# A change to a kernel

A Trainium2 kernel in raw Bass. Each change is traced through the code before it is run; then its result is given, and at the end why.

## The inputs

From the reference program:

~~~python
D_MODEL = 1024
BATCH = 1
SEQ = 256
DEPTH = 2
DEC_BATCH = 8
DEC_SEQ = 16
PAST_LEN = 128
CHUNK = 64
N_META = 16
MIX_WIDTH = D_MODEL
ATTN_WIDTH = MIX_WIDTH // 2
POOL_WIDTH = MIX_WIDTH - ATTN_WIDTH
HEAD_DIM = 64
N_HEADS = ATTN_WIDTH // (2 * HEAD_DIM)
POOL_WINDOWS = (2, 4, 8, 16)
N_POOL_GROUPS = len(POOL_WINDOWS)
POOL_GROUP_WIDTH = POOL_WIDTH // N_POOL_GROUPS
POOL_STATE = max(POOL_WINDOWS) - 1
IN_COLS = 3 * ATTN_WIDTH + POOL_WIDTH
N_EXPERTS = 16
N_EXPERT_GROUPS = 4
EXPERTS_PER_GROUP = N_EXPERTS // N_EXPERT_GROUPS
TOP_K = 2
D_EXPERT = D_MODEL // 2
Q_BLOCK = 128
ALPHA = (2 * DEPTH) ** 0.25
BETA = (8 * DEPTH) ** -0.25
LN_EPS = 1e-5
kernel_name = 'hybrid_stream_diffattn_pool_grouped_moe'
_drawn_inputs = setup_inputs
def setup_inputs(seed: int = 0) -> dict:
    key = jax.random.key(seed)
    ks = jax.random.split(key, 24)
    f32 = jnp.float32
    def nrm(k, shape, scale):
        return jax.random.normal(k, shape, f32) * scale
    v_col_scale = jnp.ones((IN_COLS,), f32).at[2 * ATTN_WIDTH:3 * ATTN_WIDTH].set(BETA)
    return {
        'x_prompt': nrm(ks[0], (BATCH, SEQ, D_MODEL), 1.0),
        'x_sample': nrm(ks[1], (DEC_BATCH, DEC_SEQ, D_MODEL), 1.0),
        'cache_k': nrm(ks[2], (DEPTH, DEC_BATCH, PAST_LEN, N_HEADS, 2 * HEAD_DIM), 1.0),
        'cache_v': nrm(ks[3], (DEPTH, DEC_BATCH, PAST_LEN, N_HEADS, 2 * HEAD_DIM), BETA),
        'state_pool': nrm(ks[4], (DEPTH, DEC_BATCH, POOL_STATE, POOL_WIDTH), 1.0),
        'meta_tokens': nrm(ks[5], (N_META, D_MODEL), 1.0),
        'ln_in_g': 1.0 + nrm(ks[6], (D_MODEL,), 0.05),
        'ln_in_b': nrm(ks[7], (D_MODEL,), 0.02),
        'w_in': nrm(ks[8], (DEPTH, D_MODEL, IN_COLS), D_MODEL ** -0.5) * v_col_scale,
        'lambda_qk': nrm(ks[9], (DEPTH, 4, HEAD_DIM), 0.1),
        'subln_w': 1.0 + nrm(ks[10], (DEPTH, 2 * HEAD_DIM), 0.05),
        'w_pool': nrm(ks[11], (DEPTH, N_POOL_GROUPS, POOL_GROUP_WIDTH, POOL_GROUP_WIDTH), POOL_GROUP_WIDTH ** -0.5),
        'pool_scale': 1.0 + nrm(ks[12], (DEPTH, POOL_WIDTH), 0.1),
        'w_out': nrm(ks[13], (DEPTH, MIX_WIDTH, D_MODEL), MIX_WIDTH ** -0.5 * BETA),
        'ln1_g': 1.0 + nrm(ks[14], (DEPTH, D_MODEL), 0.05),
        'ln1_b': nrm(ks[15], (DEPTH, D_MODEL), 0.02),
        'router_w': nrm(ks[16], (D_MODEL, N_EXPERTS), D_MODEL ** -0.5),
        'router_b': nrm(ks[17], (N_EXPERTS,), 0.01),
        'w_gate': nrm(ks[18], (DEPTH, N_EXPERTS, D_MODEL, D_EXPERT), D_MODEL ** -0.5),
        'w_up': nrm(ks[19], (DEPTH, N_EXPERTS, D_MODEL, D_EXPERT), D_MODEL ** -0.5),
        'w_down': nrm(ks[20], (DEPTH, N_EXPERTS, D_EXPERT, D_MODEL), D_EXPERT ** -0.5 * BETA),
        'ln2_g': 1.0 + nrm(ks[21], (DEPTH, D_MODEL), 0.05),
        'ln2_b': nrm(ks[22], (DEPTH, D_MODEL), 0.02),
    }
def setup_inputs(seed=0):
    import zlib
    import numpy as np
    out = dict(_drawn_inputs(seed))
    spreads = {}
    factors = {}
    for name, (base, spread) in spreads.items():
        noise = np.random.default_rng([zlib.crc32(name.encode()), seed]).standard_normal(out[name].shape)
        drawn = base * np.exp(spread * noise) if base else spread * noise
        out[name] = __import__('jax').numpy.asarray(drawn.astype(out[name].dtype))
    for name, factor in factors.items():
        out[name] = (out[name] * factor).astype(out[name].dtype)
    return out
~~~

## The kernel

This version passes the check below. Parts that the changes do not touch are left out, as marked.

~~~python
from contextlib import ExitStack
import numpy as np
import concourse.bass as bass
from concourse import mybir
F32 = mybir.dt.float32
F32R = mybir.dt.float32r
I32 = mybir.dt.int32
U32 = mybir.dt.uint32
ALU = mybir.AluOpType
ACT = mybir.ActivationFunctionType
X = mybir.AxisListType.X
DEPTH, D, NMETA, SEQ, DB, DS, PAST = 2, 1024, 16, 256, 8, 16, 128
P = 128
KT = D // P
# ... lines 15 to 20 stand in the diff
NE, NG, EPG = 16, 4, 4
DE = 512
ALPHA = float((2 * DEPTH) ** 0.25)
EPS = 1e-5
STATE = 15
WINDOWS = (2, 4, 8, 16)
SLOTS = 6
CH = 4096
GROUP = (3, 2, 1, 0)
# ... lines 30 to 36 left out
NORMS = 4
C_ID, C_LN, C_HALF, C_EARLY = 0, 128, 128 + 16 * NORMS, 130 + 16 * NORMS
C_TRI = C_EARLY
# ... lines 40 to 42 left out
C_SUB, C_SCALE, C_RW, C_RB, C_END = (C_POOL + n for n in (64, 66, 74, 202, 218))
def columns(v):
    return v.reshape(-1, P).T
def table(inputs):
# ... lines 47 to 53 left out
    scale = np.asarray(inputs["pool_scale"]).reshape(DEPTH, NG, P)[:, list(GROUP)]
# ... lines 55 to 86 left out
def tiles_of(l):
    return range(4) if l + 1 < DEPTH else range(3)
# ... lines 89 to 101 left out
CHUNK_ORDER = [m for j in range(-1, 11) for m in CHUNKS_AT[j]]
# ... lines 103 to 126 left out
def program(nc, t, o):
    ctx = ExitStack()
    with ctx:
        start = {}
        def sb(name, shape, dt=F32):
            out = ctx.enter_context(nc.sbuf_tensor(name, shape, dt))
            start[name] = nc.sbuf_base - 4 * int(np.prod(shape[1:]))
            return out
        def rounded(name, base, first, n):
            return nc.alloc_sbuf_tensor_at(name, [P, n], F32R, offset=start[base] + 4 * first)
        def sem(name):
            return ctx.enter_context(nc.semaphore(name))
# ... lines 139 to 145 stand in the diff
        N = sb("N", [P, 4885])
        DD = sb("DD", [P, 4 * NTOK])
        qz = sb("qz", [P, HEADS, DB // 2, 2, 2 * DS])
        wpool = sb("wpool", [P, 4, P])
        cols = sb("cols", [P, DEPTH])
        lam = sb("lam", [P, 8])
        stats = sb("stats", [P, 4, 16])
        gates = sb("gates", [P, 4, 2])
        idx = sb("idx", [P, 2, NE], U32)
        more_rounds = sb("more_rounds", [1, 1], I32)
        ident, tri, ones = (CT[:, c:c + P] for c in (C_ID, C_TRI, C_ONE))
        qT, kT = (QK[:, HEADS * NTOK * i:HEADS * NTOK * (i + 1)].rearrange("p (h n) -> p h n", h=HEADS)
# ... lines 158 to 165 left out
        V = M[:, 4416:6464].rearrange("p (t n) -> p t n", t=4)
# ... lines 167 to 195 left out
        counts = N[:, 0:16]
        seat0 = N[:, 788:1300].rearrange("p (t s) -> p t s", t=4)
        where8 = sb("where8", [P, 8], U32)
        rwg, rwb = sb("rwg", [P, KT, NE]), sb("rwb", [P, KT, NE])
        rw_sum, rw_all = sb("rw_sum", [P, 2, NE]), sb("rw_all", [P, 2, NE])
        offset, lgt, mean_rstd = sb("offset", [P, NE]), sb("lgt", [P, NE]), sb("mean_rstd", [P, 4])
        rw = CT[:, C_RW:C_RW + KT * NE].rearrange("p (k e) -> p k e", k=KT)
        rb_ = CT[:, C_RB:C_RB + NE]
        xg = [M[:, 1024 * i:1024 * i + 1024] for i in range(2)]
        x_hi = [rounded(f"x_hi{i}", "M", 2048 + 1024 * i, 1024) for i in range(2)]
        x_lo = [rounded("x_lo0", "N", 3840, 1024), rounded("x_lo1", "DD", 0, 1024)]
        w_hi = [rounded(f"w_hi{i}", buf, at, SUB) for i, (buf, at) in
# ... lines 208 to 219 stand in the diff
        h_hi_end, h_lo_end = rounded("h_hi_end", "M", 2048, 512), rounded("h_lo_end", "M", 2560, 512)
        ob = [M[:, 4096 + 1024 * i:5120 + 1024 * i] for i in range(2)]
        hid = M[:, 6144:6656]
        gb = M[:, 4160:6208].rearrange("p (k n) -> p k n", k=2)
        gb_two = M[:, 0:2048].rearrange("p (k n) -> p k n", k=2)
        END = DEPTH - 1
        seat_gate = N[:, 400:416]
        at_two = N[:, 416:432].rearrange("p (t k e) -> p t k e", t=4, k=2)
        at_end = N[:, 432:440].rearrange("p (t e) -> p t e", t=4)
        spread = rounded("spread", "N", 440, 2 * NTOK)[:, :].rearrange("p (e n) -> p e n", e=2)
        seat_end = [N[:, 1300 + 512 * e:1812 + 512 * e].rearrange("p (t s) -> p t s", t=4) for e in range(2)]
        ob_hi = [rounded(f"ob_hi{i}", "M", 4096 + 1024 * i, 1024) for i in range(2)]
# ... lines 232 to 234 left out
        TURN_BANKS = [(4, 7), (2, 3), (5, 6), (1, 1)]
# ... lines 236 to 246 left out
        early_in, consts_in, lq_in, gb_in = sem("early_in"), sem("consts_in"), sem("lq_in"), sem("gb_in")
# ... lines 248 to 251 left out
        ln_var, ln_rstd, z_done, h_done = sem("ln_var"), sem("ln_rstd"), sem("z_done"), sem("h_done")
# ... lines 253 to 256 left out
        ft_lo = [sem(f"ft_lo{l}") for l in range(DEPTH)]
        proj_ps, proj_sb, qz_done = sem("proj_ps"), sem("proj_sb"), sem("qz_done")
# ... lines 259 to 280 left out
        h_scaled, mean_done = sem("h_scaled"), sem("mean_done")
        zeros_set, ys_zero = sem("zeros_set"), sem("ys_zero")
        share_ps, share_in = sem("share_ps"), sem("share_in")
        end_hi, h_turned, first_kept = sem("end_hi"), sem("h_turned"), sem("first_kept")
        half_end, end_lo = sem("half_end"), sem("end_lo")
        y_in = [sem(f"y_in{i}") for i in range(4)]
        comb = sem("combined")
        y_out = sem("y_out")
        rank_moved = sem("rank_moved")
        last_mean = sem("last_mean")
        seat0_done, shared = sem("seat0_done"), sem("shared")
        xt_half_ps, xt_half_hi, xt_half_lo = sem("xt_half_ps"), sem("xt_half_hi"), sem("xt_half_lo")
# ... lines 293 to 298 stand in the diff
        OUT_SLOT = (0, 2)
        DENSE = [2, 1, 2, 1, 0, 0]
        def dense_use(s, l, rb):
            return DENSE[s] * l + PAIRS * rb
        def round_use(s, l, rb, r):
            return DENSE[s] * (l + 1) + PAIRS * (rb + r)
        def w_chunk(m):
            h, c = m // 4, m % 4
            lo = w_lo[:, h * CH:(h + 1) * CH]
            return (a.rearrange("p (k n) -> p k n", k=KT)[:, :, c * P:(c + 1) * P] for a in (ring[:, h, :], lo))
        def first_column(l, m):
            return NMETA if m % 4 == Q_ and l + 1 == DEPTH else 0
        def wp(n):
            return wp_hi[n % 4][:, :].rearrange("p (k e) -> p k e", k=KT)
# ... lines 313 to 328 left out
        def xo(what):
            k, c = XO[what]
            hi = XOq[:, k, c] if what == "heads01" else XOhi[:, k, c]
# ... lines 332 to 335 left out
        def xo_rows(k, j):
            c = slice(TC[j], TC[j] + TN[j])
            lo = OTlo[:, k, c] if k < HEADS else D4lo[:, k - HEADS, c]
# ... lines 339 to 343 left out
        def order(q):
            return (0, 1, 3, 2) if q == 0 else tuple(tiles_of((q - 1) // 2))
        def ln_count(q, n):
            return sum(len(order(p)) for p in range(q)) + n + 1
# ... lines 348 to 352 left out
        LN2 = [2, 4]
        TURNED = [0, 4, 8, 8]
        DVE_TURNS = 4
        def sum_count(l, n):
            return sum(len(order(LN2[m])) for m in range(l)) + n + 1
# ... lines 358 to 363 left out
        def turn_rows(n, half, rows):
            at = turn_at(n, 4 * half)
# ... lines 366 to 372 left out
        def _(sp):
            def load(s, view):
                n = view.shape[-1]
                sp.dma_start(ring[:, s, :].rearrange("p (k n) -> p k n", n=n), view).then_inc(landed[s], 16)
# ... lines 377 to 427 left out
            sp.dma_start(H[:, 0, :], t["x_prompt"][0, 0:P, :]).then_inc(x_in[0], 16)
            sp.dma_start(H[:, 1, :], t["x_prompt"][0, P:2 * P, :]).then_inc(x_in[1], 16)
            sp.dma_start(H[0:NMETA, 3, :], t["meta_tokens"]).then_inc(x_in[3], 16)
            sp.dma_start(H[:, 2, :], t["x_sample"].rearrange("b t n -> (b t) n")).then_inc(x_in[2], 16)
            for l in range(DEPTH):
# ... lines 433 to 435 left out
                for s in (1, 3, 2) if l > 0 else range(4):
                    load_in(l, s, more if l > 0 else 0, rb)
                    if l == 0 and s == 0:
                        for k, row in ((0, t["ln_in_g"]), (1, t["ln_in_b"])):
                            sp.dma_start(gb[:, k, :], row.partition_broadcast(P)).then_inc(gb_in, 16)
# ... lines 441 to 443 left out
                        sp.dma_start(CT[:, C_EARLY:C_END], t["table"][:, C_EARLY:C_END]).then_inc(consts_in, 16)
                for half, s in enumerate(OUT_SLOT):
                    sp.wait_ge(proj_ps, 16 * l + 1 + max(POS[4 * s + c] for c in range(4)))
                    load(s, t["w_out"][l, :, 512 * half:512 * half + 512].rearrange("(k p) n -> p k n", p=P))
                    if l == 0:
                        if half == 0:
                            sp.wait_ge(zeros_set, 1)
                        sp.dma_start(ys[half][0:768, :].rearrange("(a p) n -> p a n", p=64),
                                     zeros.unsqueeze(1).broadcast_to([64, 12, D])).then_inc(ys_zero, 16)
                        sp.dma_start(ys[half][768:2 * NTOK, :], zeros[0:32]).then_inc(ys_zero, 16)
# ... lines 454 to 466 left out
                for k, row in ((0, t["ln2_g"][l]), (1, t["ln2_b"][l])):
                    sp.dma_start(gb_two[:, k, :], row.partition_broadcast(P)).then_inc(gb_in, 16)
            for j in tiles_of(DEPTH - 1):
                dst = o["y_prompt"][0, P * j:P * (j + 1), :] if j < 2 else o["y_sample"].rearrange("b t n -> (b t) n")
                sp.wait_ge(h_done, ln_count(LN2[-1], j))
                sp.dma_start(dst, H[:, j, :]).then_inc(y_out, 16)
            sp.wait_ge(y_out, 48)
        @block.tensor
        def _(pe):
            def chunk(s, use):
                pe.wait_ge(landed[s], 16 * (use + 1))
            def turn_z(n):
# ... lines 479 to 483 left out
                for ks in (range(DVE_TURNS), range(DVE_TURNS, KT)):
                    for k in ks:
                        bank, at = turned_at(0, n, k)
# ... lines 487 to 489 left out
            def turn_sum(l, n):
# ... lines 491 to 494 left out
                pe.wait_ge(hx_act, TURNED[q] + n)
                for ks in (range(DVE_TURNS), range(DVE_TURNS, KT)):
                    for k in ks:
                        bank, at = turned_at(q, n, k)
                        mm = pe.transpose(PS[:, bank, at:at + TN[j]], H[0:TN[j], j, k * P:(k + 1) * P],
                                          ident[0:TN[j], 0:TN[j]])
# ... lines 501 to 513 stand in the diff
                pe.wait_ge(hx_dve, TURNED[q] + n + 1)
                pe.wait_ge(hx_act, TURNED[q] + n + 1)
                if n >= 1:
                    pe.wait_ge(ex_done, 4 * l + n)
                for k in range(KT):
                    mm = pe.matmul(PS[0:TN[j], 4, 0:NE], FT[:, k, TC[j]:TC[j] + TN[j]], rwg[:, k, :], start=(k == 0),
                                   stop=(k == KT - 1))
# ... lines 521 to 561 left out
            def term(n, a, b, c, start=False, stop=False):
                for k in range(KT):
                    mm = pe.matmul(PS[:, n % 2, c], a[:, k, :], b[:, k, c], start=(start and k == 0),
                                   stop=(stop and k == KT - 1))
                return mm
            def first_two(l):
                if l > 0:
# ... lines 569 to 574 stand in the diff
                early, late, whole = slice(0, TC[2]), slice(TC[2], NTOK), slice(0, NTOK)
                hi = [wp(n) for n in range(2)]
                lo = [list(w_chunk(CHUNK_ORDER[n]))[1] for n in range(2)]
                pe.wait_ge(ft_hi, 4 * l + 3)
                pe.wait_ge(wp_hi_done, 16 * l + 1)
                term(0, hi[0], FThi, early, start=True)
                pe.wait_ge(wp_lo_done, 16 * l + 1)
                term(0, lo[0], FThi, early)
                pe.wait_ge(ft_lo[l], 3)
                term(0, hi[0], FTlo, early, stop=True)
                pe.wait_ge(wp_hi_done, 16 * l + 2)
                pe.wait_ge(ft_hi, 4 * l + 4)
                term(1, hi[1], FThi, whole, start=True)
                pe.wait_ge(wp_lo_done, 16 * l + 2)
                term(1, lo[1], FThi, whole)
                term(0, hi[0], FThi, late, start=True)
                term(0, lo[0], FThi, late)
                pe.wait_ge(ft_lo[l], 4)
                term(0, hi[0], FTlo, late, stop=True).then_inc(proj_ps, 1)
                term(1, hi[1], FTlo, whole, stop=True).then_inc(proj_ps, 1)
            def proj(l, m):
# ... lines 596 to 607 stand in the diff
                pe.wait_ge(state_in, 16 * (l + 1))
                for g in range(4):
                    mm = pe.transpose(PS[:, bank, g * 120:(g + 1) * 120], spin[0:120, g * P:(g + 1) * P],
                                      ident[0:120, 0:120])
                mm.then_inc(task_ps, 1)
            def rows_turned(l, kind, h):
                bank = task_bank(l, TASK[l][kind, h])
                c, src = {"v": (V_, vT), "u": (U_, D4[:, h, :])}[kind]
                pe.wait_ge(proj_sb, 16 * l + POS[chunk_of(c, h)] + 1)
                for y, x in enumerate((1, 2) if kind == "u" else range(4)):
                    mm = pe.transpose(PS[0:TN[x], bank, y * P:(y + 1) * P], src[:, TC[x]:TC[x] + TN[x]], ident)
                mm.then_inc(task_ps, 1)
            def pooled(l, g):
# ... lines 621 to 628 left out
                pe.matmul(PS[:, bank, 0:NTOK], wpool[:, g, :], D4[:, g, :], start=True, stop=True).then_inc(task_ps, 1)
            def scores(l, i):
# ... lines 631 to 633 left out
                if kind == "frames0":
                    pe.wait_ge(proj_sb, 16 * l + POS[chunk_of(K_, h)] + 1)
# ... lines 636 to 718 left out
            def out_part(l, n, ks, halves=(0, 1), first=False, last=False):
                j = order(LN1[l])[n]
                for k in ks:
                    hi, lo = xo_rows(k, j)
# ... lines 723 to 730 left out
            def out_early(l, j):
                if j == 11:
                    pe.wait_ge(proj_sb, 16 * (l + 1))
# ... lines 734 to 801 left out
            def first_x(l, n):
                tiles = order(LN1[l])
                j = tiles[n]
                pe.wait_ge(h_done, ln_count(LN1[l], n))
# ... lines 806 to 845 left out
            def moe_round(l, rb, r, seated):
# ... lines 847 to 856 left out
                def up_half(i, par, n, js, by_halves=False):
                    E = 16 * (rb + r) + 2 * i + par
                    for j in js:
                        lo = quarter(3 * par + n, j)[1]
# ... lines 861 to 895 left out
                def down(i, par, first, js=range(4), hidden=(h_hi, h_lo), bank=5):
# ... lines 897 to 905 left out
                    for j in js:
                        lo = quarter(5 if par == 0 else 2, j)[1]
# ... lines 908 to 920 left out
                def down_end(E, bank):
                    for half in range(2):
                        e = slice(half * 512, (half + 1) * 512)
                        for j in (2, 3):
                            lo = quarter(2, j)[1]
# ... lines 926 to 1015 left out
            for l in range(DEPTH):
# ... lines 1017 to 1023 left out
                with pe.If(more > 0):
                    pe.wait_ge(sum_kept[l], len(tiles_of(l)))
# ... lines 1026 to 1036 left out
        def _(dve):
# ... lines 1038 to 1046 left out
            def ln_front(q, j):
# ... lines 1048 to 1053 left out
                dve.tensor_scalar(st[:, 14:15], st[:, 13:14], EPS, None, ALU.add).then_inc(ln_var, 1)
            def ln_z(n):
# ... lines 1056 to 1058 left out
                dve.wait_ge(ln_rstd, n + 1)
# ... lines 1060 to 1063 left out
            def ln_h_gain(q, n, out):
                j = order(q)[n]
                if n == 0:
                    dve.wait_ge(gb_in, 32 * (q + 1))
                return did(dve.scalar_tensor_tensor(out, H[0:TN[j], j, :], stats[0:TN[j], j, 12:13],
                                                    gb[0:TN[j], 0, :], ALU.subtract, ALU.mult))
            def ln_h_shift(q, n, src, gained_at):
                j = order(q)[n]
                after(gained_at)
                dve.scalar_tensor_tensor(H[0:TN[j], j, :], src, stats[0:TN[j], j, 15:16], gb[0:TN[j], 1, :], ALU.mult,
                                         ALU.add).then_inc(h_done, 1)
            def turned_h(n):
# ... lines 1076 to 1079 left out
                for k in range(DVE_TURNS):
                    c = C_LN + k
                    bank, at = turned_at(0, n, k)
# ... lines 1083 to 1110 left out
            def ft_rest(q, n):
# ... lines 1112 to 1114 left out
                dve.tensor_tensor(FTlo[:, :, c], FT[:, :, c], FThi[:, :, c].bitcast(F32), ALU.subtract
                                  ).then_inc(ft_lo[0], 1)
            def w_split(l, n):
                w, lo = w_chunk(CHUNK_ORDER[n])
                dve.wait_ge(wp_hi_done, 16 * l + n + 1)
                dve.tensor_tensor(lo, w, wp(n).bitcast(F32), ALU.subtract).then_inc(wp_lo_done, 1)
            def wo_split(l, half, quarter):
                w, hi, lo = wo(half, quarter)
                dve.wait_ge(wo_hi_done, wo_count(l, half, quarter))
                dve.tensor_tensor(lo, w, hi.bitcast(F32), ALU.subtract).then_inc(wo_lo_done, 1)
            def front(l, i):
# ... lines 1126 to 1131 left out
                if kind == "meta":
# ... lines 1133 to 1137 left out
                    dve.tensor_tensor(xm, xm, mx.unsqueeze(2).broadcast_to([NMETA, 8, NMETA]),
                                      ALU.subtract).then_inc(score_max, 1)
# ... lines 1140 to 1207 left out
            def qz_filled(l, h):
                dve.wait_ge(proj_sb, 16 * l + POS[chunk_of(Q_, h)] + 1)
# ... lines 1210 to 1213 left out
            def choose(l, n, offset_at, placed_at):
# ... lines 1215 to 1245 left out
                dve.tensor_tensor(mask[p, j, :], oh[p, j, 0, :], oh[p, j, 1, :], ALU.add).then_inc(mask_done, 1)
# ... lines 1247 to 1274 left out
            def index(rb, r, bank):
                dve.wait_ge(idx_ps, rb + r + 1)
                dve.tensor_scalar(idx[:, :, :], PS[:, bank, 0:2 * NE].rearrange("p (k e) -> p k e", k=2), FAR, None,
                                  ALU.add).then_inc(idx_ready, 1)
                return dve.tensor_copy(seat_gate, PS[:, bank, 2 * NE:3 * NE])
            def last_share(l, partial):
                dve.wait_ge(share_ps, l + 1)
                after(partial)
                dve.tensor_tensor(seat_gate, seat_gate, PS[:, 5, 0:NE], ALU.add).then_inc(share_in, 1)
# ... lines 1284 to 1304 left out
            def moe_round(l, rb, r, seated):
# ... lines 1306 to 1319 left out
                def split_up(i, par, n, js):
                    E = 16 * (rb + r) + 2 * i + par
                    for j in js:
                        w, lo = quarter(3 * par + n, j)
                        dve.wait_ge(up_hi, 8 * E + 4 * n + j + 1)
                        dve.tensor_tensor(lo, w, w_hi[j][:, :].bitcast(F32), ALU.subtract).then_inc(up_lo, 1)
                def split_down(i, par, js):
                    E = 16 * (rb + r) + 2 * i + par
                    for j in js:
                        w, lo = quarter(5 if par == 0 else 2, j)
# ... lines 1330 to 1348 left out
                def first_rest():
                    dve.wait_ge(end_hi, 3 * l + 1)
                    dve.scalar_tensor_tensor(ob_lo[0][:, :].rearrange("p (b n) -> p b n", b=2), PS[:, 5:7, :],
                                             seat_gate[:, NE - 2:NE - 1],
                                             ob_hi[0][:, :].bitcast(F32).rearrange("p (b n) -> p b n", b=2),
                                             ALU.mult, ALU.subtract).then_inc(o_sb, 1)
                def last_rest(half):
                    c = slice(512 * half, 512 * half + 512)
                    dve.wait_ge(end_hi, 3 * l + 2 + half)
                    dve.scalar_tensor_tensor(ob_lo[1][:, c], PS[:, half, :], seat_gate[:, NE - 1:NE],
                                             ob_hi[1][:, c].bitcast(F32), ALU.mult, ALU.subtract).then_inc(end_lo, 1)
# ... lines 1360 to 1447 left out
            def sum_added(l, n, accum_out):
                j = order(LN2[l])[n]
                bank = SUM_BANKS[n]
                dve.wait_ge(sum_ps, sum_count(l, n))
                dve.wait_ge(y_in[j], 32 * (l + 1))
                h = H[0:TN[j], j, :].rearrange("p (b n) -> p b n", b=2)
                return dve.scalar_tensor_tensor(h, PS[0:TN[j], bank:bank + 2, :], 1.0, h, ALU.mult,
                                                ALU.add, accum_out=accum_out)
            def mean_taken(l, n):
                j = order(LN2[l])[n]
                st = stats[0:TN[j], j, :]
                c = did(sum_added(l, n, st[:, 12:13]))
# ... lines 1460 to 1465 stand in the diff
                if n == 0:
                    dve.wait_ge(gb_in, 32 * (LN2[l] + 1))
                dve.wait_ge(mean_done, sum_count(l, n))
                return did(dve.scalar_tensor_tensor(gained_rows[n % 2][p], H[p, j, :], stats[p, j, 13:14],
                                                    gb_two[p, 0, :], ALU.add, ALU.mult))
            def shifted(l, n, c):
                j = order(LN2[l])[n]
                p = slice(0, TN[j])
                after(c)
                dve.wait_ge(ln_rstd, ln_count(LN2[l], n))
                dve.scalar_tensor_tensor(H[p, j, :], gained_rows[n % 2][p], stats[p, j, 15:16], gb_two[p, 1, :],
                                         ALU.mult, ALU.add).then_inc(h_done, 1)
            def turned_rest(l, n):
# ... lines 1479 to 1485 left out
                last.then_inc(ft_lo[l + 1], 1)
            def other_rounds(l, rb, R):
# ... lines 1488 to 1492 left out
                dve.wait_ge(sum_kept[l], len(tiles_of(l)))
# ... lines 1494 to 1496 left out
                dve.wait_ge(rest_in[l], 32 * len(tiles_of(l)))
                dve.memset(PS[:, :, :], 0.0).then_inc(sum_kept[l], 1)
                dve.wait_ge(sum_kept[l], len(tiles_of(l)) + 1)
            def closing(l):
                if l + 1 == DEPTH:
                    for n in range(len(tiles_of(l))):
                        mean_taken(l, n)
                    gain_at = gained(l, 0)
                    for n in range(len(tiles_of(l))):
                        shifted(l, n, gain_at)
                        if n + 1 < len(tiles_of(l)):
# ... lines 1508 to 1530 stand in the diff
            for n, j in enumerate(order(0)):
                dve.wait_ge(x_in[j], 16)
                ln_front(0, j)
                if n >= 1:
                    ln_z(n - 1)
                if n >= 2:
# ... lines 1537 to 1539 left out
            w_split(0, 0)
# ... lines 1541 to 1566 left out
            for l in range(DEPTH):
# ... lines 1568 to 1591 left out
                for n, j in enumerate(tiles):
# ... lines 1593 to 1616 left out
                    dve.wait_ge(ln_rstd, ln_count(q, n))
# ... lines 1618 to 1633 left out
                rb = rb + R
        @block.scalar
        def _(act):
            def load_gb(q, g, b):
                for k, row in ((0, g), (1, b)):
                    act.dma_start(gb[:, k, :], row.partition_broadcast(P)).then_inc(gb_in, 16)
            def load_ck(l, h):
# ... lines 1641 to 1651 stand in the diff
                act.wait_ge(hx_ps, 2 * (TURNED[q] + n) + 2)
                bank, _ = turned_at(q, n, DVE_TURNS)
                act.activation(FT[:, DVE_TURNS:KT, TC[j]:TC[j] + TN[j]],
                               PS[:, bank, :].rearrange("p (k n) -> p k n", k=KT - DVE_TURNS)[:, :, 0:TN[j]], ACT.Copy
                               ).then_inc(hx_act, 1)
            def turned_h(n):
                j = order(0)[n]
                act.wait_ge(hx_ps, 2 * n + 2)
                for k in range(DVE_TURNS, KT):
                    c = C_LN + k
                    bank, at = turned_at(0, n, k)
# ... lines 1663 to 1665 left out
            def ft_split(q, n):
# ... lines 1667 to 1670 left out
                act.activation(FThi[:, :, c], FT[:, :, c], ACT.Copy).then_inc(ft_hi, 1)
            def w_split(l, rb, n):
                m = CHUNK_ORDER[n]
                h = m // 4
                if all(POS[4 * h + c] >= n for c in range(4)):
                    act.wait_ge(landed[h], 16 * (dense_use(h, l, rb) + 1))
                if n >= 4:
                    act.wait_ge(proj_ps, 16 * l + n - 3)
                act.activation(wp(n), list(w_chunk(m))[0], ACT.Copy).then_inc(wp_hi_done, 1)
            def squared_rows(l, n):
                j = order(LN2[l])[n]
                p = slice(0, TN[j])
                act.wait_ge(mean_done, sum_count(l, n))
                if n >= 1:
                    act.wait_ge(ln_var, ln_count(LN2[l], n - 1))
                act.activation(square_rows[p], H[p, j, :], ACT.Square, bias=stats[p, j, 13:14], accum_out=stats[p, j, 14:15]).then_inc(ln_var, 1)
            def squared_last(l, j):
                p = slice(0, TN[j])
# ... lines 1689 to 1694 stand in the diff
                act.wait_ge(h_turned, 4 * l + n + 1)
                for half, bank in enumerate(TURN_BANKS[n]):
                    k = slice(4 * half, 4 * half + 4)
                    last = act.activation(FThi[:, k, c], turn_rows(n, half, TN[j]),
                                          ACT.Copy)
                last.then_inc(ft_hi, 1)
            def proj(l, m):
                h, c, n = m // 4, m % 4, POS[m]
                act.wait_ge(proj_ps, 16 * l + n + 1)
                if c == V_ and h > 0:
# ... lines 1705 to 1711 stand in the diff
                return 4 + i % 2, emptied(l, i)[1]
            def state_kept(l):
                bank, _ = task(l, "state", 0)
                act.activation(stT, PS[:, bank, 0:480].rearrange("p (g n) -> p g n", g=4),
                               ACT.Copy).then_inc(task_act, 1)
            def k_rows(l, heads):
                for h in heads:
# ... lines 1719 to 1721 left out
                    act.activation(kout[:, 0:3, c], PS[:, bank, 0:384].rearrange("p (t e) -> p t e", t=3), ACT.Copy)
                    act.activation(kmeta[:, c], PS[0:NMETA, bank, 384:512], ACT.Copy).then_inc(k_kept, 1)
# ... lines 1724 to 1731 left out
            def v_rows(l, h):
                bank, done = task(l, "v", h)
                dst = V[:, :, h * P:(h + 1) * P]
                act.activation(dst[:, 0:3, :], PS[:, bank, 0:384].rearrange("p (t e) -> p t e", t=3), ACT.Copy)
                act.activation(dst[0:NMETA, 3, :], PS[0:NMETA, bank, 384:512], ACT.Copy).then_inc(task_act, 1)
# ... lines 1737 to 1744 left out
            def u_rows(l, g):
# ... lines 1746 to 1748 left out
                else:
                    act.wait_ge(h_done, ln_count(LN2[l - 1], 3) if l else ln_count(0, 3))
                act.activation(uout, PS[:, bank, 0:256].rearrange("p (t e) -> p t e", t=2),
                               ACT.Copy).then_inc(task_act, 1)
# ... lines 1753 to 1757 left out
            def pooled(l, g):
                bank, _ = task(l, "pm", g)
                if g == 1:
                    act.activation(rw_all[:, :, :].rearrange("p k e -> p (k e)"), PS[:, bank, NTOK:NTOK + 2 * NE],
                                   ACT.Copy).then_inc(rw_in, 1)
                act.activation(D4[:, g, :], PS[:, bank, 0:NTOK], ACT.Copy,
                               scale=CT[:, C_SCALE + 4 * l + g:C_SCALE + 4 * l + g + 1]).then_inc(task_act, 1)
            def exps(l, i):
# ... lines 1766 to 1768 left out
                if kind == "meta":
                    xm = x[0:NMETA].rearrange("p m n -> p (m n)")[:, 0:128]
                    act.activation(xm, xm, ACT.Exp, scale=SCALE).then_inc(exp_done, 1)
# ... lines 1772 to 1778 left out
            def squared(l, i):
                if UNITS[l][i][0] == "meta":
                    bank, _ = task(l, "meta_av", i)
                    for g in range(HEADS):
                        last = act.activation(N[0:NMETA, P * g:P * g + P], PS[0:NMETA, bank, g * P:(g + 1) * P], ACT.Square,
                                              scale=P ** -0.5, accum_out=ssq[0:NMETA, 12 + g:13 + g])
# ... lines 1785 to 1801 left out
            def wo_split(l, rb, half, quarter):
                s = OUT_SLOT[half]
                w, hi, _ = wo(half, quarter)
# ... lines 1805 to 1810 left out
                act.activation(hi, w, ACT.Copy).then_inc(wo_hi_done, 1)
            def xo_split(l, what, task):
                x, hi, _ = xo(what)
                act.wait_ge(task_act, emptied(l, TASK[l][task])[1])
                act.activation(hi, x, ACT.Copy).then_inc(xo_hi, 1)
            def moe_round(l, rb, r, seated):
# ... lines 1817 to 1830 left out
                def split_up(i, par, n, js):
                    E = E0 + 2 * i + par
                    for j in js:
# ... lines 1834 to 1841 left out
                        act.activation(w_hi[j][:, :], quarter(3 * par + n, j)[0], ACT.Copy).then_inc(up_hi, 1)
                def split_down(i, par, js, last=False):
                    E = E0 + 2 * i + par
                    for j in js:
# ... lines 1846 to 1852 left out
                        act.activation(w_hi[j][:, :], quarter(5 if par == 0 else 2, j)[0], ACT.Copy).then_inc(down_hi, 1)
# ... lines 1854 to 1857 left out
                def hid_turned(i, par, hi=h_hi):
                    E = E0 + 2 * i + par
                    act.wait_ge(ht_ps, E + 1)
                    act.activation(hi[:, :], PS[:, 4, :], ACT.Copy).then_inc(ht_hi, 1)
                def result(i, par, bank=5):
# ... lines 1863 to 1868 left out
                    act.activation(ob[par].rearrange("p (b n) -> p b n", b=2), PS[:, bank:bank + 2, :], ACT.Copy,
                                   scale=seat_gate[:, bass.ds(2 * i + par, 1)]).then_inc(o_sb, 1)
                def first_rounded():
                    act.wait_ge(down_used, 4 * (E0 + NE - 2) + 4)
                    act.activation(ob_hi[0][:, :].rearrange("p (b n) -> p b n", b=2), PS[:, 5:7, :], ACT.Copy,
                                   scale=seat_gate[:, NE - 2:NE - 1]).then_inc(end_hi, 1)
# ... lines 1875 to 1925 left out
                if seated:
                    n = NTOK if l == 0 else P * len(tiles_of(l))
                    act.wait_ge(spread_ps, l + 1)
                    act.activation(spread[:, :, 0:n], PS[:, 2:4, 0:n], ACT.Copy).then_inc(spread_sb, 1)
# ... lines 1930 to 1939 left out
                    act.wait_ge(o_sb, E0 + NE - 1)
                    result(PAIRS - 1, 1, 0)
            def closing(l, rb):
                if l + 1 == DEPTH:
                    for n in range(len(tiles_of(l))):
                        squared_rows(l, n)
# ... lines 1946 to 1959 stand in the diff
            act.wait_ge(early_in, 16)
            rb = 0
            act.activation(lam[:, 7:8], CT[:, C_ID:C_ID + 1], ACT.Exp)
            turned_h(0)
            turned_h(1)
            w_split(0, rb, 0)
            ft_split(0, 0)
            ft_split(0, 1)
            turned_h(2)
            ft_split(0, 2)
            w_split(0, rb, 1)
            turned_h(3)
            ft_split(0, 3)
            w_split(0, rb, 2)
# ... lines 1974 to 1980 stand in the diff
                        w_split(l, rb, POS[m] + 3)
                    proj(l, m)
                    if l == 0 and POS[m] == 0:
# ... lines 1984 to 1989 stand in the diff
                    if j % 3 == 0 and 1 < h <= HEADS:
                        load_cv(l, h - 1)
                    if j < 11:
                        for m in CHUNKS_AT[j]:
                            if POS[m] + 3 < 16:
                                w_split(l, rb, POS[m] + 3)
# ... lines 1996 to 2064 left out
        def _(pool):
# ... lines 2066 to 2071 left out
            def ln_power(q, n):
                p = slice(0, TN[order(q)[n]])
                j = order(q)[n]
                pool.wait_ge(ln_var, ln_count(q, n))
                if q in LN1 and n + 1 == len(order(q)):
                    then(pool.tensor_scalar(stats[p, j, 14:15], stats[p, j, 14:15], 1.0 / D, EPS, ALU.mult, ALU.add))
                pool.tensor_tensor(stats[p, j, 15:16], stats[p, j, 14:15], half[p, 0:1], ALU.pow
                                   ).then_inc(ln_rstd, 1)
# ... lines 2080 to 2084 left out
            def row_power(l, n):
                j = order(LN2[l])[n]
                st = stats[0:TN[j], j, :]
                pool.wait_ge(ln_var, ln_count(LN2[l], n))
                then(pool.tensor_scalar(st[:, 14:15], st[:, 14:15], 1.0 / D, EPS, ALU.mult, ALU.add))
                pool.tensor_tensor(st[:, 15:16], st[:, 14:15], half[0:TN[j], 0:1], ALU.pow).then_inc(ln_rstd, 1)
            def results_added(l):
                pool.wait_ge(h_scaled, l + 1)
                for k in range(2):
                    for j in order(LN2[l]):
                        if k == 1:
                            pool.wait_ge(y_in[j], 32 * l + 16)
                        pool.dma_start(H[0:TN[j], j, :], result_rows(l, k, j), accum_op=ALU.add).then_inc(y_in[j], 16)
            def rest_added(l):
                for k in range(2):
                    for j in tiles_of(l):
                        pool.dma_start(H[0:TN[j], j, :], result_rows(l, k, j), accum_op=ALU.add).then_inc(rest_in[l], 16)
                    pool.wait_ge(rest_in[l], 16 * (k + 1) * len(tiles_of(l)))
            def pooling_sums(l, g):
                pool.wait_ge(proj_sb, 16 * l + POS[chunk_of(U_, g)] + 1)
# ... lines 2105 to 2114 left out
                src, s, lo = ue, 1, 0
                for n in range(GROUP[g] + 1):
                    dst = (wa, wb)[n % 2]
# ... lines 2118 to 2120 left out
            def pooling_means(l, g):
# ... lines 2122 to 2129 left out
                pool.tensor_tensor(D4[:, g, DEC:NTOK].rearrange("p (b n) -> p b n", b=DB),
                                   win[:, EXT:EW].rearrange("p (b n) -> p b n", b=DB)[:, :, STATE:STATE + DS],
                                   dec[:, :, STATE:STATE + DS], ALU.subtract).then_inc(d4_done, 1)
            def xo_rest(l, what):
                x, hi, lo = xo(what)
                pool.wait_ge(xo_hi, xo_count(l, what))
                pool.tensor_tensor(lo, x, hi.bitcast(F32), ALU.subtract).then_inc(xo_lo, 1)
# ... lines 2137 to 2163 left out
            def rows_out(l, n):
                j = order(LN1[l])[n]
                pool.wait_ge(h_done, ln_count(LN1[l], n))
                pool.dma_start(xs[P * j:P * j + TN[j], :], H[0:TN[j], j, :]).then_inc(xs_out, 16)
# ... lines 2168 to 2208 left out
            for l in range(DEPTH):
# ... lines 2210 to 2251 left out
                pool.wait_ge(xs_out, 64 * l + 16 * len(tiles_of(l)))
# ... lines 2253 to 2261 left out
                with pool.Else():
                    for j in tiles_of(l):
                        pool.wait_ge(y_in[j], 32 * (l + 1))
                    pool.dma_start(ys[l][0:768, :].rearrange("(a p) n -> p a n", p=64),
                                   zeros.unsqueeze(1).broadcast_to([64, 12, D])).then_inc(ys_again[l], 16)
                    pool.dma_start(ys[l][768:2 * NTOK, :], zeros[0:32]).then_inc(ys_again[l], 16)
# ... lines 2268 to 2316 left out
~~~

## The check

Each version is built for the chip and then run in the instruction-level simulator with its race detector on. The run must end, and the outputs must be finite and agree with the reference within bounds. A version can fail by a data race, a semaphore race, a deadlock, NaN or inf, wrong values, a read of memory that it has not written, or a refusal by the build. The simulator fills memory that was never written with NaN and refuses most reads of bytes that still belong to an earlier tile.

## Change 1, to the kernel above

~~~diff
--- before.py
+++ after.py
@@ -15,6 +15,7 @@
 HEADS, HD = 4, 64
 AW = HEADS * 2 * HD
 NTOK = NMETA + SEQ + DB * DS
+WIDE = NTOK + 2
 TC = [16, 144, 272, 0]
 TN = [128, 128, 128, 16]
 DEC = TC[2]
@@ -139,7 +140,7 @@
         PS = ctx.enter_context(nc.psum_tensor("PS", [P, 8, 512], F32))
         ring = sb("ring", [P, SLOTS, CH])
         H = sb("H", [P, 4, D])
-        FT = sb("FT", [P, KT, NTOK])
+        FT = sb("FT", [P, KT, WIDE])
         QK = sb("QK", [P, 2 * HEADS * NTOK])
         CT = sb("CT", [P, C_END - 0])
         M = sb("M", [P, 7216])
@@ -208,12 +209,13 @@
                 enumerate((("QK", 0), ("N", 2816), ("QK", SUB), ("QK", 2 * SUB)))]
         w_lo = rounded("w_lo", "ring", 0, SLOTS * CH)
         wp_hi = [rounded(f"wp_hi{i}", "ring", 4 * CH + SUB * i, SUB) for i in range(4)]
-        FThi = rounded("FThi", "ring", 5 * CH, KT * NTOK)[:, :].rearrange("p (k n) -> p k n", k=KT)
-        FTlo = rounded("FTlo", "FT", 0, KT * NTOK)[:, :].rearrange("p (k n) -> p k n", k=KT)
+        FThi = rounded("FThi", "ring", 5 * CH, KT * WIDE)[:, :].rearrange("p (k n) -> p k n", k=KT)
+        FTlo = rounded("FTlo", "FT", 0, KT * WIDE)[:, :].rearrange("p (k n) -> p k n", k=KT)
+        diag = [N[:, 1536 + 128 * i:1664 + 128 * i] for i in range(4)]
         wo_hi = [rounded(f"wo_hi{i}", "ring", s * CH, CH)[:, :].rearrange("p (k n) -> p k n", k=KT)
                  for i, s in enumerate((1, 4))]
         XOq = rounded("XOq", "QK", 0, 2 * NTOK)[:, :].rearrange("p (k n) -> p k n", k=2)
-        XOhi = rounded("XOhi", "FT", 0, KT * NTOK)[:, :].rearrange("p (k n) -> p k n", k=KT)
+        XOhi = rounded("XOhi", "FT", 0, KT * WIDE)[:, :].rearrange("p (k n) -> p k n", k=KT)
         OTlo = rounded("OTlo", "M", 2048, HEADS * NTOK)[:, :].rearrange("p (k n) -> p k n", k=HEADS)
         D4lo = rounded("D4lo", "DD", 0, 4 * NTOK)[:, :].rearrange("p (k n) -> p k n", k=4)
         h_hi, h_lo = rounded("h_hi", "M", 6656, 512), rounded("h_lo", "DD", 1024, 512)
@@ -293,6 +295,9 @@
         pool_past_wait = sem("pool_past_wait")
         seat_end_done, spread_ps, spread_sb, sum_ps = (
             sem("seat_end_done"), sem("spread_ps"), sem("spread_sb"), sem("sum_ps"))
+        h_gained, diag_done, bias_hi, shift_in = (
+            sem("h_gained"), sem("diag_done"), sem("bias_hi"), sem("shift_in"))
+        shift_cols = sb("shift_cols", [P, 16])
         sum_kept, rest_in, ys_again = ([sem(f"{what}{l}") for l in range(DEPTH)]
                                        for what in ("sum_kept", "rest_in", "ys_again"))
         block = ctx.enter_context(nc.Block())
@@ -501,13 +506,14 @@
                     mm.then_inc(hx_ps, 1)
             def turn_h(l, n):
                 j = order(LN2[l])[n]
-                pe.wait_ge(h_done, ln_count(LN2[l], n))
+                pe.wait_ge(h_gained, n + 1)
+                pe.wait_ge(diag_done, n + 1)
                 if n == 2:
                     pe.wait_ge(comb, 3 * (l + 1))
                 for k in range(KT):
                     at = turn_at(n, k)
-                    mm = pe.transpose(PS[:, TURN_BANKS[n][k // 4], at:at + TN[j]],
-                                      H[0:TN[j], j, k * P:(k + 1) * P], ident[0:TN[j], 0:TN[j]])
+                    mm = pe.matmul(PS[:, TURN_BANKS[n][k // 4], at:at + TN[j]], H[0:TN[j], j, k * P:(k + 1) * P],
+                                   diag[n][0:TN[j], 0:TN[j]], start=True, stop=True)
                 mm.then_inc(h_turned, 1)
             def logits(l, n):
                 j, q = order(LN1[l])[n], LN1[l]
@@ -569,6 +575,7 @@
                     turn_h(l - 1, 2)
                     turn_h(l - 1, 3)
                     pe.wait_ge(ft_hi, 4 * l + 4)
+                    pe.wait_ge(bias_hi, 1)
                     proj(l, CHUNK_ORDER[0])
                     proj(l, CHUNK_ORDER[1])
                     return
@@ -596,12 +603,12 @@
                 n = POS[m]
                 if n >= 2:
                     pe.wait_ge(proj_sb, 16 * l + n - 1)
-                hi, lo, c = wp(n), list(w_chunk(m))[1], slice(first_column(l, m), NTOK)
+                hi, lo, c = wp(n), list(w_chunk(m))[1], slice(first_column(l, m), WIDE if l > 0 else NTOK)
                 pe.wait_ge(wp_hi_done, 16 * l + n + 1)
                 term(n, hi, FThi, c, start=True)
                 pe.wait_ge(wp_lo_done, 16 * l + n + 1)
                 term(n, lo, FThi, c)
-                pe.wait_ge(ft_lo[l], 4)
+                pe.wait_ge(ft_lo[l], 5 if l > 0 else 4)
                 term(n, hi, FTlo, c, stop=True).then_inc(proj_ps, 1)
             def state_turned(l):
                 bank = task_bank(l, TASK[l]["state", 0])
@@ -1460,6 +1467,26 @@
                 after(c)
                 dve.sem_inc(first_kept if n == 0 else comb, 1)
                 dve.tensor_scalar(st[:, 13:14], st[:, 12:13], -1.0 / D, None, ALU.mult).then_inc(mean_done, 1)
+            def gained_here(l, n):
+                j = order(LN2[l])[n]
+                p = slice(0, TN[j])
+                if n == 0:
+                    dve.wait_ge(gb_in, 32 * (LN2[l] + 1))
+                dve.wait_ge(mean_done, sum_count(l, n))
+                dve.wait_ge(ln_var, ln_count(LN2[l], n))
+                dve.scalar_tensor_tensor(H[p, j, :], H[p, j, :], stats[p, j, 13:14], gb_two[p, 0, :], ALU.add,
+                                         ALU.mult).then_inc(h_gained, 1)
+            def bias_rest(l):
+                b = C_LN + 16 * LN2[l] + KT
+                dve.wait_ge(bias_hi, 1)
+                dve.tensor_tensor(FTlo[:, :, NTOK:WIDE], CT[:, b:b + KT].unsqueeze(2).broadcast_to([P, KT, 2]),
+                                  FThi[:, :, NTOK:WIDE].bitcast(F32), ALU.subtract).then_inc(ft_lo[l + 1], 1)
+            def rows_finished(l):
+                dve.wait_ge(h_turned, 4)
+                dve.wait_ge(ln_rstd, ln_count(LN2[l], 3))
+                for n, j in enumerate(tiles_of(l + 1)):
+                    dve.scalar_tensor_tensor(H[:, j, :], H[:, j, :], stats[:, j, 15:16], gb_two[:, 1, :], ALU.mult,
+                                             ALU.add).then_inc(h_done, 2 if n == 2 else 1)
             def gained(l, n):
                 j = order(LN2[l])[n]
                 p = slice(0, TN[j])
@@ -1508,23 +1535,21 @@
                             gain_at = gained(l, n + 1)
                     return
                 mean_taken(l, 0)
-                gain0 = gained(l, 0)
-                shifted(l, 0, gain0)
                 mean_taken(l, 1)
-                gain1 = gained(l, 1)
+                gained_here(l, 0)
                 mean_taken(l, 2)
-                shifted(l, 1, gain1)
-                gain2 = gained(l, 2)
+                gained_here(l, 1)
                 mean_taken(l, 3)
-                shifted(l, 2, gain2)
-                gain3 = gained(l, 3)
-                shifted(l, 3, gain3)
+                gained_here(l, 2)
+                gained_here(l, 3)
                 w_split(l + 1, 0)
                 for n in range(4):
                     turned_rest(l, n)
+                bias_rest(l)
                 w_split(l + 1, 1)
                 w_split(l + 1, 2)
                 w_split(l + 1, 3)
+                rows_finished(l)
             w_read = {}
             then(dve.memset(lam[:, 6:7], EPS))
             then(dve.memset(qz[:, :, :, :, :].rearrange("p h c o t -> p (h c o t)"), 0.0))
@@ -1641,11 +1666,13 @@
                 if h > 0:
                     act.wait_ge(score_ps, BASE[l] + 3 * h)
                 elif l > 0:
-                    act.wait_ge(h_done, ln_count(LN2[l - 1], 3))
+                    act.wait_ge(h_gained, 4)
                 act.dma_start(M[:, 0:1024], t["cache_k"][l, h]).then_inc(ck_in, 16)
             def load_cv(l, h):
                 if h > 0:
                     act.wait_ge(cv_used, HEADS * l + h)
+                elif l > 0:
+                    act.wait_ge(h_done, ln_count(LN2[l - 1], 3))
                 act.dma_start(M[:, 1024:2048], t["cache_v"][l, h]).then_inc(cv_in, 16)
             def turned_sum(q, n):
                 j = order(q)[n]
@@ -1689,6 +1716,16 @@
                 act.wait_ge(last_mean, l + 1)
                 act.activation(square_rows[p], H[p, j, :], ACT.Square, scale=-1.0, bias=stats[p, j, 12:13],
                                accum_out=stats[p, j, 14:15]).then_inc(ln_var, 1)
+            def diagonal(l, n):
+                j = order(LN2[l])[n]
+                p = slice(0, TN[j])
+                act.wait_ge(ln_rstd, ln_count(LN2[l], n))
+                act.activation(diag[n][p, 0:TN[j]], ident[p, 0:TN[j]], ACT.Copy, scale=stats[p, j, 15:16]
+                               ).then_inc(diag_done, 1)
+            def bias_rounded(l):
+                b = C_LN + 16 * LN2[l] + KT
+                act.activation(FThi[:, :, NTOK:WIDE], CT[:, b:b + KT].unsqueeze(2).broadcast_to([P, KT, 2]), ACT.Copy
+                               ).then_inc(bias_hi, 1)
             def turned_hi(l, n):
                 j = order(LN2[l])[n]
                 c = slice(TC[j], TC[j] + TN[j])
@@ -1705,7 +1742,13 @@
                     act.wait_ge(task_ps, TASK_BASE[l] + TASK[l]["v", h - 1] + 1)
                 dst = {Q_: qT[:, h, :], K_: kT[:, h, :], V_: vT, U_: D4[:, h, :]}[c]
                 at = slice(first_column(l, m), NTOK)
-                act.activation(dst[:, at], PS[:, n % 2, at], ACT.Copy).then_inc(proj_sb, 1)
+                if l > 0:
+                    act.activation(shift_cols[:, n:n + 1], PS[:, n % 2, NTOK:NTOK + 1], ACT.Copy).then_inc(shift_in, 1)
+                    act.wait_ge(shift_in, n + 1)
+                    act.activation(dst[:, at], PS[:, n % 2, at], ACT.Identity,
+                                   bias=shift_cols[:, n:n + 1]).then_inc(proj_sb, 1)
+                else:
+                    act.activation(dst[:, at], PS[:, n % 2, at], ACT.Copy).then_inc(proj_sb, 1)
             def task(l, kind, n):
                 i = TASK[l][kind, n]
                 act.wait_ge(task_ps, TASK_BASE[l] + i + 1)
@@ -1946,14 +1989,19 @@
                     return
                 squared_rows(l, 0)
                 squared_rows(l, 1)
+                diagonal(l, 0)
+                squared_rows(l, 2)
+                diagonal(l, 1)
                 turned_hi(l, 0)
-                squared_rows(l, 2)
+                bias_rounded(l)
+                squared_rows(l, 3)
+                diagonal(l, 2)
                 w_split(l + 1, rb, 0)
+                diagonal(l, 3)
                 turned_hi(l, 1)
-                squared_rows(l, 3)
-                w_split(l + 1, rb, 1)
                 turned_hi(l, 2)
                 turned_hi(l, 3)
+                w_split(l + 1, rb, 1)
                 w_split(l + 1, rb, 2)
                 w_split(l + 1, rb, 3)
             act.dma_start(CT[:, 0:C_EARLY], t["table"][:, 0:C_EARLY]).then_inc(early_in, 16)
@@ -1974,7 +2022,8 @@
             for l in range(DEPTH):
                 act.dma_start(spin[0:120, :], t["state_pool"][l].rearrange("b s n -> (b s) n")).then_inc(state_in, 16)
                 load_ck(l, 0)
-                load_cv(l, 0)
+                if l == 0:
+                    load_cv(l, 0)
                 act.dma_start(wpool[:, :, :], t["w_pool"][l].rearrange("g c e -> c g e")).then_inc(wpool_in, 16)
                 for m in CHUNKS_AT[-1]:
                     if l == 0 or POS[m] > 0:
@@ -1984,6 +2033,8 @@
                         act.wait_ge(lam_sum, DEPTH)
                         act.activation(lam[:, 2:6], lam[:, 2:6], ACT.Exp).then_inc(lam_exp, 1)
                 state_kept(l)
+                if l > 0:
+                    load_cv(l, 0)
                 units = len(UNITS[l])
                 for j in range(15):
                     h = j // 3
~~~

### Trace

1. The hunks in order.
- `WIDE = NTOK + 2` = 402; FT, FThi, FTlo and XOhi become 8 × 402 floats per partition.
- `diag`: four [128,128] views of N at 1536 to 2048.
- New semaphores `h_gained, diag_done, bias_hi, shift_in`; new tensor `shift_cols` [P,16].
- PE `turn_h`: matmul of H with `diag[n]` in place of a transpose; new waits. `first_two` waits `bias_hi`; `proj` uses columns up to 402 and `ft_lo` 5 in layer 1.
- DVE: `gained_here`, `bias_rest`, `rows_finished`; `closing` reordered.
- ACT: `load_ck` waits `h_gained` 4, `load_cv` waits `h_done`; `diagonal`, `bias_rounded`, two-step `proj`, reordered `closing`, `load_cv(1,0)` after `state_kept`.

2. Sizes. FThi starts at ring 5·4096 and takes 3216 ≤ 4096 floats, so it stays in slot 5. FTlo and XOhi take 3216 of FT's 3216. FT grows 64 bytes and `shift_cols` adds 64; growth is small, and the width of CT (C_END) depends on left-out lines. A projection writes 402 fp32 columns, or 16..402 for Q in the last layer: 1608 bytes at most, inside one 2 KiB bank. Counts 402 and 386 stay even.

3. Algebra. `gained_here` leaves H = (h − mean)·gain. The matmul gives out[d,t] = Σ_s H[s,d]·diag[s,t] = H[t,d]·rstd[t], with [16,128] and [16,16] operands for the meta tile. The ln2 shift is missing from FT. Columns 400 and 401 hold the shift, and a projected column 400 is Wᵀb, which ACT adds as a per-partition bias. Wᵀ(z+b) = Wᵀz + Wᵀb, so q, k, v and u are right. Each transposing matmul uses start=True and writes its columns once, so cleared bits in a shared bank lose no sum.

4. Does `b = C_LN + 16 * LN2[l] + KT` pick the right column? LN2[0] = 2, so b = 128 + 32 + 8 = 168. The constant `C_HALF` = 128 + 16·NORMS gives 16 columns per norm, and layer 0 reads a norm's gain at `C_LN + k` for k in 0..7. Norm 2 in order is ln2 of layer 0, with its second eight columns after its gain. The filling lines are left out; the printed layout agrees. These columns lie below C_EARLY, loaded under `early_in`, which ACT awaits; DVE's read follows `bias_hi` from ACT.

5. Layer-0 closing, deadlock. DVE: mean 0, mean 1, gain 0, mean 2, gain 1, mean 3, gain 2, gain 3. ACT: squares 0, 1, diagonal 0, squares 2, diagonal 1, turned_hi 0, bias, squares 3, diagonal 2, w_split 0, diagonal 3.
- `gained_here(0)` waits `ln_var` 9, given by squares 0, which needs only mean 0.
- squares 2 needs mean 2, after gain 0: met.
- `diagonal(1)` needs `ln_rstd` 10, which needs `ln_var` 10: met.
- `turned_hi(0)` needs `h_turned` 1: PE needs `h_gained` 1 and `diag_done` 1, both earlier.
- squares 3 needs mean 3, after gain 1, which waits `ln_var` 10: met.
- gain 3 waits `ln_var` 12 from squares 3. DVE's `w_split(1,0)` follows and waits for ACT's, which sits after diagonal 2: no return edge.
The remaining question is PE: turn_h(0) now needs mean 1. If PE issued it before the work for tile 1's sum, a cycle would exist. The placement of turn_h 0 and 1 is left out. turn_h 2 and 3 stand in `first_two`, after the sums. Nothing printed makes the cycle.

6. H hazards. Does `gained_here` overwrite rows ACT still squares? It waits `ln_var` for that tile, so the square has completed. Its own read of the DVE sum waits `mean_done`. `rows_finished` rewrites H after `h_turned` 4, so PE has read all four tiles; that also orders it after `h_gained`, which matters since the Trainium skill's VectorE page says the pipeline flush does not make a same-engine read-after-write safe. It reads stats column 15 after `ln_rstd` 12.

7. `h_done` counting. tiles_of(1) is range(3), so increments are 1, 1, 2 = 4, ending at 12 = ln_count(2,3). The meta tile gets no final H row, and layer 1 uses the final H rows of tiles 0 to 2 only. An increment of 2 on one instruction is unusual; the overview of the Trainium skill pairs compute with steps of 1. All waits are ≥, and a wait for 11 is met only with 12, which is later, not earlier. No printed line has the build refuse it, so this remains a small doubt.

8. The M region. `gb_two` gain is M[0:1024], shift M[1024:2048]. cache_k lands on the first after `h_gained` 4, when the last gain read is complete. cache_v lands on the second after `h_done` 12, the completion of the last shift read. Does moving `load_cv(1,0)` behind `state_kept` lock? State needs PE projections and `state_in`; `rows_finished` needs `h_turned`, `ln_rstd` and the four `w_split`s, whose ACT halves stand in `closing`. None needs cache_v.

9. FT bias columns. `bias_rounded` writes FThi 400:402; `bias_rest` waits `bias_hi` 1 and makes `ft_lo[1]` 4 + 1 = 5. PE waits `ft_hi` 8, `bias_hi` 1, then `ft_lo[1]` 5. Layer 0 stops at column 400, so never-written columns are not read. Chunk 1 overwrites bank 1, where tile 3 was turned; chunk 0 waits `ft_lo` 5 first on PE's in-order queue, so DVE's last read of bank 1 is done.

10. ACT `proj`, layer 1. For n = 0, column 0 of `shift_cols` is written, `shift_in` becomes 1, waited; n = 7 waits 8; n = 15 waits 16. Calls follow CHUNK_ORDER, so POS rises by one each time. `proj_sb` comes only with the second read, so the bank is not released early. Identity is a filler function beside Copy in the shipped sets, so no table fault.

11. `diag` in N. In layer 0's closing, named overlaps are `seat_end` (1300..2324), used with `spread` at END only; `seat0` ends at 1300 and `w_hi1` starts at 2816. `square_rows` is placed in left-out lines. Layer-1 writers of N follow ACT's `turned_hi(3)`, which waits `h_turned` 4, or follow projections, so PE has read diag. `ident` supplies off-diagonal zeros, so every read diag byte is written.

12. Weighing. The riskiest new access is cache_v's load over the shift row, closed by `act.wait_ge(h_done, ln_count(LN2[l - 1], 3))`. Residual doubts are the unseen PE placement of turn_h 0 and the unseen home of `square_rows`; neither shows a fault in print. The forecast is a pass.

Verdict before the run: it passes the check (chance of passing: 77 in 100).

### Result

The version passed the check. It also gave the right result on a Trainium2 chip.

## Why change 1 passed

A near version failed with a data race:

~~~text
RaceCondition: Single-core race (core 0)
WRITE(N) without proper synchronization with prior op READ(spread_74) which is PE instruction #2371, but this WRITE is only synchronized with PE instructions through #2363.
Prior Instruction I-2824 :  PE Matmult out=[dt.float32@PS_set+512:[[4096, 128], [1, 512]]] in=[dt.float32r@x_lo1_52_set+512:[[1024, 128], [1, 512]], dt.float32r@spread_74_set+656:[[800, 128], [1, 128]]] start_tensor_calc=False stop_tensor_calc=True tile_size=(128, 128) tile_position=(0, 0)  update:S[sum_ps]++1
[cut]
~~~

From that version to this one:

~~~diff
--- before.py
+++ after.py
@@ -212,5 +212,5 @@
         FThi = rounded("FThi", "ring", 5 * CH, KT * WIDE)[:, :].rearrange("p (k n) -> p k n", k=KT)
         FTlo = rounded("FTlo", "FT", 0, KT * WIDE)[:, :].rearrange("p (k n) -> p k n", k=KT)
-        diag = [N[:, 1024 + 128 * i:1152 + 128 * i] for i in range(4)]
+        diag = [N[:, 1536 + 128 * i:1664 + 128 * i] for i in range(4)]
         wo_hi = [rounded(f"wo_hi{i}", "ring", s * CH, CH)[:, :].rearrange("p (k n) -> p k n", k=KT)
                  for i, s in enumerate((1, 4))]
~~~

The easiest break was the home of the four scale blocks. `spread` is `rounded("spread", "N", 440, 2 * NTOK)`, floats 440 to 1240 of N, and ACT fills it in layer 0 too (`n = NTOK if l == 0 else`). PE's sums still read it while the closing begins.

`diag = [N[:, 1536 + 128 * i:1664 + 128 * i]` covers 1536 to 2048, outside it. The near version used 1024 to 1536, whose first two blocks overlap `spread`. Its message names a PE read at `spread` offset 656, 128 wide: N 1096 to 1224. The ACT write is not named; it is likely `diagonal(l, 0)`, block 1024 to 1152. That call follows `squared_rows(l, 1)`, which waits `mean_done` 2, so it knows of two sums; the named matmul raises `sum_ps` and looks like the third.

The new place still lies on `seat_end` (1300 to 2324). ACT waits `spread_ps` before copying `spread`, hence before its diagonals. That PE's last read of `seat_end` precedes `spread_ps` is likely; the line is left out.

The rule comes from the message: a write needs synchronization with another engine's earlier read of the same bytes.

The trace in hindsight. The forecast was right. Step 11 should have decided it and closed on a false fact: `seat_end` "used with `spread` at END only". ACT copies `spread` with `n = NTOK if l == 0`, so it is live in layer 0, and the near run shows a PE read of it there. The range 440 to 1240 was never compared with the blocks, nor was the wait on `spread_ps` cited for `seat_end`.

The pass settles step 5's open place of the first `turn_h`, step 7's increment of 2 and step 11's unseen `square_rows`; steps 5 and 11 rested on left-out lines, while step 7's line is printed and only the run could show that it is accepted. The other recounted numbers hold: 3216 floats, 1608 bytes, column 168, `h_done` 12.

To carry over. When new scratch is carved from a shared buffer, list every named view with its float range and last reader in that phase, and check which waits the new writer has actually passed, since PE may still be reading for a later tile.
